# Bidirectional state-space scan and windowed attention, gated, normalised and projected

A Trainium2 kernel in Tile, and a series of changes to it. Each change is traced through the code, then its result is given.

The kernel projects normalised inputs with matmuls whose operands are split into `hi` and `lo` parts, then runs a convolution and a two-direction block scan for each of two groups. For each group the skip term is stored to the DRAM scratch `yb_d`, the backward loop adds its terms there by accumulating DMA, and the forward loop adds its own. `gate_y` multiplies the finished y by `zt`, stores it to `y_d` and leaves partial sums of squares, which `add_sums` reduces by matmul with `ones` into `ssq`; `rsqrt` turns these into `rs_s`. The attention loop then runs 32 steps while `feed` interleaves matmuls from `outputs` on the tensor engine, and `pe` keeps those matmuls in trace order. Data dependencies and slot releases are tracked by the framework, and pools with a few slots per tag bound how far work can run ahead.

## The inputs

The reference program's inputs, by name, type and shape:

~~~text
x: float32 [1, 1024, 1024]
norm_in_g: float32 [1024]
w_in: float32 [1024, 5152]
conv_w: float32 [5, 1536]
conv_b: float32 [1536]
dt_bias: float32 [2, 16]
a_log: float32 [2, 16]
d_skip: float32 [16]
ssd_norm_g: float32 [1024]
rel_bias: float32 [32, 16]
sink: float32 [16]
attn_norm_g: float32 [1024]
w_out: float32 [1, 2048, 1024]
final_norm_g: float32 [1024]
~~~

## The kernel

This version passes the check below. Parts that the changes do not touch are left out, as marked.

~~~python
from contextlib import ExitStack
import numpy as np
import concourse.bass as bass
import concourse.tile as tile
from concourse import bass_utils, mybir
from concourse.masks import make_identity
from concourse._compat import with_exitstack
F32 = mybir.dt.float32
F32R = mybir.dt.float32r
AF = mybir.ActivationFunctionType
ALU = mybir.AluOpType
PSUM = bass.MemoryType.PSUM
P = 128
S = 1024
D = 1024
NSB = S // P
NKB = D // P
H2 = S // 2
NG = 2
HPG = 8
NH = 16
NKV = 4
EPS = 1e-6
NEG = -1e30
XBC0, Z0, Q0, K0, GA0 = 0, 12, 20, 28, 30
NBLK = 38
# ... lines 27 to 45 left out
):
    nc = tc.nc
    V, A, G, T = nc.vector, nc.scalar, nc.gpsimd, nc.tensor
    def scratch(name, shape, dt):
        if dbg is not None and name in dbg:
            return dbg[name]
        return tc.dram_tile(shape, dt, name=name)
# ... lines 53 to 65 left out
    def pool(stack, name, bufs=1, **kw):
        return stack.enter_context(
            tc.tile_pool(name=name, bufs=bufs, reuse_waits="tile", **kw))
    const = pool(ctx, "const", side="left")
    psum = pool(ctx, "psum", space=PSUM)
    def bank(tag):
        return psum.tile([P, 512], F32, tag=tag, name=tag,
                         bufs={"mm": 3, "t": 2, "s": 2, "y": 1}[tag])
    prm_sb = const.tile([P, 96], F32, name="prm_sb")
# ... lines 75 to 77 left out
    ident = const.tile([P, P], F32, name="ident")
    make_identity(nc, ident)
    nhalf = const.tile([P, 16], F32, name="nhalf")
    G.memset(nhalf, -0.5)
    ones = const.tile([P, P], F32, name="ones")
    G.memset(ones, 1.0)
    cw = prm_sb[:, 8:80]
    dt = const.tile([P, 2, NSB, NH], F32, name="dt")
    ncs = const.tile([P, 2, NSB, NH], F32, name="ncs")
    wst = const.tile([P, 2, NSB, NH], F32, name="wst")
    dec = const.tile([P, 2, NSB, NH], F32, name="dec")
    ssq = const.tile([P, NG, NSB], F32, name="ssq")
    snk = const.tile([P, NH // 2], F32, name="snk")
    nsnk = const.tile([P, NH // 2], F32, name="nsnk")
    def load_parameters():
        nc.sync.dma_start(out=prm_sb, in_=prm)
    def rsqrt(dst, src, scale, eps):
        n = src.shape[1]
        V.tensor_scalar(out=dst, in0=src, scalar1=scale, scalar2=eps, op0=ALU.mult, op1=ALU.add)
        return G.tensor_tensor(out=dst, in0=dst, in1=nhalf[:, 0:n], op=ALU.pow)
    def in_line(line, trace):
        with ExitStack() as st:
            for ins in line.values():
                st.enter_context(tc.issue_after(ins.ins))
            ins = trace()
        line[str(ins.ins.engine)] = ins
        return ins
# ... lines 105 to 107 left out
    hhi = [hp.tile([P, NKB, H2], F32R, name=f"hhi{i}") for i in range(2)]
    hlo = [hp.tile([P, NKB, H2], F32R, name=f"hlo{i}") for i in range(2)]
    nsplit = [0]
    def load_split(src, shape, wpool, tag="w", eng=None):
        raw = wpool.tile(shape, F32, tag=tag + "raw", name=tag + "raw", bufs=1 if tag != "w" else 3)
        nc.sync.dma_start(out=raw, in_=src)
        hi = wpool.tile(shape, F32R, tag=tag + "hi", name=tag + "hi")
        lo = wpool.tile(shape, F32R, tag=tag + "lo", name=tag + "lo")
        A.activation(out=hi, in_=raw, func=AF.Copy)
        nsplit[0] += 1
        eng = eng or (G if nsplit[0] % 3 == 0 else V)
        eng.tensor_tensor(out=lo, in0=raw, in1=hi.bitcast(F32), op=ALU.subtract)
        return hi, lo
    def proj_steps(ps, ws, sh, cols=slice(0, H2)):
        hi, lo = ws
        n = 0
        for kb in range(NKB):
            for l, r in ((hi, hhi), (hi, hlo), (lo, hhi)):
                yield T.matmul(ps, lhsT=l[:, kb, :], rhs=r[sh][:, kb, cols],
                               start=(n == 0), stop=(n == 3 * NKB - 1))
                n += 1
    def proj_half(ws, sh):
        ps = bank("mm")
        for _ in proj_steps(ps, ws, sh):
            pass
        return ps
    def proj_T(blk):
        if blk in early:
            return early.pop(blk)
        ws = load_split(w_blk[blk], [P, NKB, P], wp)
        return [proj_half(ws, sh) for sh in range(2)]
# ... lines 139 to 143 left out
    def group_tiles():
        return (gp.tile([P, S], F32, tag="BT", name="BT"), gp.tile([P, S], F32, tag="CT", name="CT"),
                [gp.tile([P, NSB, P], F32R, tag=f"Bk{i}", name=f"Bk{i}") for i in range(2)], gp.tile([P, NSB, 512], F32, tag="xk", name="xk"))
# ... lines 147 to 150 left out
    def rows(t, src, n):
        nc.sync.dma_start(out=t, in_=bass.AP(tensor=src.tensor, offset=src.offset, ap=[[0, P], [1, n]]))
        return t
    def small_tables():
        both = rows(s1.tile([P, NH], F32, name="sink2"), sink, NH), rows(s1.tile([P, NH], F32, name="dsk2"), d_skip, NH)
        dtb = rows(s1.tile([P, 32], F32, name="dtb"), dt_bias, 32)
        Ab = rows(s1.tile([P, 32], F32, name="Ab"), a_log, 32)
        rb = s1.tile([64, NH], F32, name="rb")
        G.memset(rb, NEG)
        nc.sync.dma_start(out=rb[0:32], in_=rel_bias)
        dsk = gp.tile([P, NH // 2], F32, name="dsk")
        msk = gp.tile([P, 2, P], F32, name="msk")
        nc.sync.dma_start(out=msk, in_=c_tri)
        return both, dtb, Ab, rb, dsk, msk
    xts = [cp.tile([P, S + 4], F32, tag="pad", name="xt0")[:, 0:D]]
    xts += [tiles[3][:, 2 * i:2 * i + 2, :].rearrange("p b e -> p (b e)") for i in range(4)]
    xts += [cp.tile([P, S + 4], F32, tag="pad", name="xt5")[:, 0:D], tiles[1], tiles[0]]
    raw = {}
    for sb, xt in enumerate(xts):
# ... lines 170 to 172 left out
        if sb in (1, 3):
            blk = XBC0 + 7 + sb
            raw[blk] = wp.tile([P, NKB, P], F32, tag="wraw", name="wraw", bufs=3)
            nc.sync.dma_start(out=raw[blk], in_=w_blk[blk])
    whi = s1.tile([P, NKB, 288], F32R, tag="wvhi", name="wvhi")
    wlo = s1.tile([P, NKB, 288], F32R, tag="wvlo", name="wvlo")
    wvraw = s1.tile([P, NKB, 288], F32, tag="wvraw", name="wvraw")
# ... lines 180 to 182 left out
    line = {}
    def ordered(trace):
        return in_line(line, trace)
    def split_first(blk):
        hi = wp.tile([P, NKB, P], F32R, tag="whi", name="whi")
        lo = wp.tile([P, NKB, P], F32R, tag="wlo", name="wlo")
        ordered(lambda: A.activation(out=hi, in_=raw[blk], func=AF.Copy))
        for k in (slice(0, 4), slice(4, 8)):
            ordered(lambda: G.tensor_tensor(out=lo[:, k], in0=raw[blk][:, k], in1=hi[:, k].bitcast(F32), op=ALU.subtract))
        pre[blk] = hi, lo
    sq, rt = {}, {}
    def square(i):
        junk = cp.tile([P, D], F32, tag="acc", name="junk")
        sq[i] = ss = s1.tile([P, 1], F32, tag="ss", name="ss", bufs=8)
        if i % 2 == 0:
            ordered(lambda: V.tensor_tensor_reduce(out=junk, in0=xts[i], in1=xts[i], scale=1.0, scalar=0.0,
                                                   op0=ALU.mult, op1=ALU.add, accum_out=ss))
        else:
            ordered(lambda: A.activation(out=junk, in_=xts[i], func=AF.Square, accum_out=ss))
    def root(i):
        rt[i] = rs = s1.tile([P, 1], F32, tag="rs", name="rs", bufs=8)
        ordered(lambda: V.tensor_scalar(out=rs, in0=sq[i], scalar1=1.0 / D, scalar2=EPS, op0=ALU.mult, op1=ALU.add))
        ordered(lambda: G.tensor_tensor(out=rs, in0=rs, in1=nhalf[:, 0:1], op=ALU.pow))
    def scale(i):
        ordered(lambda: V.tensor_scalar(out=xts[i], in0=xts[i], scalar1=rt[i], scalar2=None, op0=ALU.mult))
    tbanks = {}
    def turn(i):
        q, j = divmod(i, 2)
        if j == 0:
            tbanks[q] = [bank(t) for t in ("mm t s y", "t s t s", "t s t s", "t s y t")[q].split()]
        for kb in range(NKB):
            o = (kb // 4) * 256 + j * P
            ordered(lambda: T.transpose(tbanks[q][kb % 4][:, o:o + P], xts[i][:, kb * P:(kb + 1) * P], ident))
    def pad_tile():
        pad = cp.tile([P, S + 4], F32, tag="pad", name="pad")
        G.memset(pad[:, 0:2], 0.0)
        G.memset(pad[:, S + 2:S + 4], 0.0)
        return pad
# ... lines 221 to 276 left out
    def conv(blk, dst):
# ... lines 278 to 281 left out
        acc = cp.tile([P, S], F32, tag="acc", name="acc")
# ... lines 283 to 291 left out
    def to_tokens(src, dst, lo=None):
        for sh in range(2):
            ps = bank("t")
            for j in range(4):
                c = sh * 4 + j
                T.transpose(ps[:, j * P:(j + 1) * P], src[:, c * P:(c + 1) * P], ident)
            c = slice(sh * 4, (sh + 1) * 4)
            pv = ps.rearrange("p (c e) -> p c e", c=4)
            A.activation(out=dst[:, c, :], in_=pv, func=AF.Copy)
            if lo is not None:
                V.tensor_tensor(out=lo[:, c, :], in0=pv, in1=dst[:, c, :].bitcast(F32), op=ALU.subtract)
    def conv_bc(g, BT, CT, Bk):
        conv(8 + g, BT)
        to_tokens(BT, *Bk)
        conv(10 + g, CT)
    conv_bc(0, *tiles[:3])
    with s1c:
        A.activation(out=Ab, in_=Ab, func=AF.Exp)
        tri = msk
        dtr = s1.tile([P, NSB, 32], F32, name="dtr")
        for sb in range(NSB):
# ... lines 313 to 321 left out
            vt = s1.tile([P, NKV, 2, 64], F32R, tag="vt", name="vt", bufs=2)
# ... lines 323 to 328 left out
        t1 = s1.tile([P, 256], F32, name="t1")
        t2 = s1.tile([P, 256], F32, name="t2")
        t3 = s1.tile([P, 256], F32, name="t3")
# ... lines 332 to 342 left out
        av = s1.tile([P, 2, NSB, NH], F32, name="av")
# ... lines 344 to 353 left out
        for d in range(2):
            T.matmul(ps[:, d * P:(d + 1) * P], lhsT=av[:, d].rearrange("p c h -> p (c h)"),
                     rhs=tri[:, d, :], start=True, stop=True)
        csT = s1.tile([P, 2, P], F32, name="csT")
        V.tensor_copy(csT, ps[:, 0:256].rearrange("p (d l) -> p d l", d=2))
        nc.sync.dma_start(out=cs_d.rearrange("d c l -> c d l"), in_=csT)
        esT = s1.tile([P, 2, P], F32, name="esT")
        A.activation(out=esT, in_=csT, func=AF.Exp)
        for d in range(2):
            for a in range(2):
                r = es_d[d, 4 * a:4 * a + 1, :]
                nc.sync.dma_start(out=bass.AP(tensor=r.tensor, offset=r.offset, ap=[[HPG * P, NG * NSB], [P, 4], [1, P]]),
                                  in_=esT[a:P:2, d, :])
        ps = bank("t")
# ... lines 368 to 371 left out
        ps = bank("t")
        T.matmul(ps[:, 0:256], lhsT=ones, rhs=av.rearrange("p d c h -> p (d c h)"), start=True, stop=True)
        A.activation(out=dec.rearrange("p d c h -> p (d c h)"), in_=ps[:, 0:256], func=AF.Exp)
        V.tensor_tensor(out=t1, in0=ps[:, 0:256], in1=cf, op=ALU.add)
# ... lines 376 to 378 left out
        hot = s1.tile([33, 512], F32, name="hot")
        nc.sync.dma_start(out=hot, in_=c_hot)
        ps = bank("t")
        T.matmul(ps[0:NH, :], lhsT=rb[0:33, :], rhs=hot, start=True, stop=True)
        vec = s1.tile([NH, 512], F32, name="vec")
        V.tensor_copy(vec, ps[0:NH, :])
# ... lines 385 to 387 left out
    def gate_half(dst):
        def finish(sh, ps):
            th = ev.tile([P, H2], F32, tag="hi", name="gth")
            A.activation(out=th, in_=ps, func=AF.Tanh, scale=0.5)
            zt = ev.tile([P, H2], F32, tag="lo", name="gz")
            V.scalar_tensor_tensor(out=zt, in0=th, scalar=1.0, in1=ps, op0=ALU.add, op1=ALU.mult)
            nc.sync.dma_start(out=dst[:, sh * H2:(sh + 1) * H2], in_=zt)
        return finish
    def qk_half(store, scale):
        def finish(sh, ps):
            hi = ev.tile([P, H2], F32R, tag="hi", name="qhi")
            lo = ev.tile([P, H2], F32R, tag="lo", name="qlo")
            A.activation(out=hi, in_=ps, func=AF.Copy, scale=scale)
            V.scalar_tensor_tensor(out=lo, in0=ps, scalar=scale, in1=hi.bitcast(F32),
                                   op0=ALU.mult, op1=ALU.subtract)
            store(0, sh, hi.bitcast(F32))
            store(1, sh, lo.bitcast(F32))
        return finish
    def store_k(b):
        def store(i, sh, t):
            (nc.sync if i else nc.scalar).dma_start(out=k_d[i, 2 * b:2 * b + 2].rearrange("h d s -> (h d) s")[:, sh * H2:(sh + 1) * H2], in_=t)
        return store
    def store_q(b):
        def store(i, sh, t):
            for j in range(2):
                (nc.sync if i else nc.scalar).dma_start(out=q_d[b // 2, i, :, 8 * sh:8 * sh + 8, 2 * (b % 2) + j, :],
                                  in_=t[j * 64:(j + 1) * 64, :].rearrange("d (c q) -> d c q", q=64))
        return store
    PRE, QUOTA, FIRST, RB = 1, 20, 2, 3
    FORWARD = ((1, 1), (1, 1), (0, 1), (1, 1), (1, 1), (0, 1), (1, 1), (1, 1))
    STEP = "q0 q1 f4 t1 s f3 t2 f4 q2 f3 t0 f4 q3 w1 g f4 w2 s f4 w0 c"
# ... lines 419 to 426 left out
    def fetch():
        n = split[0] + len(raws)
        if n < len(chores) and len(raws) < RB:
            kb, c = chores[n]
            raw = yp.tile([P, 512], F32, tag="oraw", name="oraw", bufs=RB)
            nc.sync.dma_start(out=raw, in_=w_out[kb * P:(kb + 1) * P, c:c + 512])
            raws.append(raw)
# ... lines 434 to 449 left out
    def chores_up_to(n):
        while split[0] < n:
            chore()
    def projections():
        def half(ws, sh, finish):
            ps = bank("mm")
            yield from proj_steps(ps, ws, sh)
            finish(sh, ps)
            yield None
# ... lines 459 to 471 left out
    def fill(n):
        while n:
            if next(left) is None:
                n -= 1
    sp = pool(ssd, "sp", bufs=2, side="right")
    def hb(t, d, c, g):
        return t[:, d, c, g * HPG:(g + 1) * HPG]
    def bc(t, n):
        return t.unsqueeze(2).broadcast_to([P, HPG, n])
    def v3(t):
        return t.rearrange("p (h d) -> p h d", h=HPG)
    KB = 5
    kvs, qts, kv_pools = {}, {}, []
    def load_kv(kv, hf):
        b0, p = 3 * hf, kv_pools[kv % 2]
        khh = p.tile([P, KB * P], F32R, tag="khh", name="khh", bufs=1)
        kll = p.tile([P, KB * P], F32R, tag="kll", name="kll", bufs=1)
        for t, hl in ((khh, 0), (kll, 1)):
            for half in range(2):
                nc.sync.dma_start(out=t[half * 64:(half + 1) * 64, :].bitcast(F32),
                                  in_=k_d[hl, kv, :, b0 * P:(b0 + KB) * P])
        bias = p.tile([P, 2, 320], F32, tag="bias", name="bias", bufs=1)
        for h in range(4):
            r = rep_d[kv * 4 + h, 0:1, 127:447]
            nc.sync.dma_start(out=bias[(h % 2) * 64:(h % 2 + 1) * 64, h // 2, :],
                              in_=bass.AP(tensor=r.tensor, offset=r.offset, ap=[[511, 64], [1, 320]]))
        vt = p.tile([P, KB, P], F32R, tag="vt", name="vt", bufs=1)
        nc.sync.dma_start(out=vt.bitcast(F32), in_=v_d[kv, b0:b0 + KB].rearrange("b t c -> t b c"))
        kvs[kv, hf] = khh, kll, vt, bias
    def load_q(kv, qb):
        qt = kv_pools[0].tile([P, 2, 4, 64], F32R, tag="qt", name="qt", bufs=3)
        nc.sync.dma_start(out=qt.rearrange("p s h q -> p (s h q)").bitcast(F32),
                          in_=q_d[kv, :, :, 2 * qb:2 * qb + 2].rearrange("i d s h q -> (i d) (s h q)"))
        qts[kv, qb] = qt
    sums = []
    def gate_y(g, c, behind, p=None):
        zt = (p or sp).tile([P, 4, P], F32, tag="zt", name="zt", bufs=1)
        yg = yp.tile([P, 512], F32, tag="y", name="y", bufs=3) if p else sp.tile([P, 512], F32, tag="yg", name="yg", bufs=1)
        with ExitStack() as st:
            if behind is not None:
                st.enter_context(tc.issue_after(behind.ins))
            nc.sync.dma_start(out=yg, in_=yb_d[g, c])
            nc.sync.dma_start(out=zt, in_=z_d[g * 4:(g + 1) * 4, :, c * P:(c + 1) * P].rearrange("b p s -> p b s"))
        y2 = zt.rearrange("p b s -> p (b s)")
        G.tensor_tensor(out=yg, in0=yg, in1=y2, op=ALU.mult)
        A.activation(out=y2, in_=yg, func=AF.Square)
        nc.scalar.dma_start(out=y_d[g, c], in_=yg)
        G.tensor_tensor(out=y2[:, 0:256], in0=y2[:, 0:256], in1=y2[:, 256:512], op=ALU.add)
        sqs = y2[:, 0:P] if p else sp.tile([P, P], F32, tag="sqs", name="sqs", bufs=6)
        G.tensor_tensor(out=sqs, in0=y2[:, 0:P], in1=y2[:, P:256], op=ALU.add)
        sums.append((g, c, sqs))
    def add_sums(order=lambda trace: trace(), count=4):
        ps = bank("t")
        todo = sums[:count]
        del sums[:count]
        for i, (g, c, t) in enumerate(todo):
            order(lambda: T.matmul(ps[:, i:i + 1], lhsT=t, rhs=ones[:, 0:1], start=True, stop=True))
        g, c, t = todo[0]
        V.tensor_copy(ssq[:, g, c:c + count], ps[:, 0:count])
    for g in range(NG):
        if g > 0:
            tiles = group_tiles()
            conv_bc(g, *tiles[:3])
        BT, CT, Bk, xk = tiles
        for b in range(4):
            cv = cp.tile([P, S], F32, tag="acc", name="cv")
            th = conv(4 * g + b, cv)
            A.activation(out=th, in_=cv, func=AF.Copy, scale=dsk[:, 4 * g + b:4 * g + b + 1])
            skip = nc.sync.dma_start(out=yb_d[g, :, :, b * P:(b + 1) * P].rearrange("c p l -> p c l"),
                              in_=th.rearrange("p (c l) -> p c l", c=NSB))
            to_tokens(cv, xk[:, :, b * P:(b + 1) * P])
            if g > 0:
                gate_y(g - 1, b, skip)
        if g == NG - 1:
            cpc.close()
            kv_pools.append(pool(ctx, "kvp", side="left"))
        def weighted(c, d):
            xd = sp.tile([P, 512], F32, tag="xd", name="xd")
            G.tensor_tensor(out=v3(xd), in0=v3(xk[:, c, :]), in1=bc(hb(wst, d, c, g), 64), op=ALU.mult)
            xh = sp.tile([P, 512], F32R, tag="xh", name="xh", bufs=1)
            xl = sp.tile([P, 512], F32R, tag="xl", name="xl", bufs=1)
            A.activation(out=xh, in_=xd, func=AF.Copy)
            V.tensor_tensor(out=xl, in0=xd, in1=xh.bitcast(F32), op=ALU.subtract)
            return xh, xl, xh
        def advance(Sold, c, d):
            ps = bank("s")
            for i, (b, x) in enumerate(zip((Bk[0], Bk[0], Bk[1]), weighted(c, d))):
                T.matmul(ps, lhsT=b[:, c, :], rhs=x, start=i == 0, stop=i == 2)
            Sn = sp.tile([P, 512], F32, tag="S", name=f"S{d}")
            if Sold is None:
                A.activation(out=Sn, in_=ps, func=AF.Copy)
            else:
                G.tensor_tensor(out=v3(Sn), in0=v3(Sold), in1=bc(hb(dec, d, c, g), 64), op=ALU.mult)
                V.tensor_tensor(out=Sn, in0=Sn, in1=ps, op=ALU.add)
            return Sn
        def y_off(Sx, c, d, dst):
            et = sp.tile([P, 4, P], F32, tag="et", name="et")
            r = es_d[d, c * NH + g * HPG:c * NH + g * HPG + 1, :]
            for a in range(2):
                last = nc.sync.dma_start(out=et[a * 64:(a + 1) * 64].rearrange("p b l -> p (b l)"),
                                  in_=bass.AP(tensor=r.tensor, offset=r.offset + a * 4 * P, ap=[[0, 64], [1, 4 * P]]))
            ps = bank("s")
            for b in range(4):
                T.matmul(ps[:, b * P:(b + 1) * P], lhsT=Sx[:, b * P:(b + 1) * P],
                         rhs=CT[:, c * P:(c + 1) * P], start=True, stop=True)
            V.tensor_tensor(out=dst, in0=ps, in1=et.rearrange("p b l -> p (b l)"), op=ALU.mult)
            return last
        Sb = None
        for c in range(NSB - 1, -1, -1):
            if Sb is not None:
                yo = sp.tile([P, 512], F32, tag="yo", name="yo", bufs=3)
                skip = y_off(Sb, c, 1, yo)
                G.dma_start(out=yb_d[g, c], in_=yo, accum_op=ALU.add)
            if c > 0:
                Sb = advance(Sb, c, 1)
            if g > 0 and c >= 4:
                gate_y(g - 1, 11 - c, skip)
            if g > 0 and c == 2:
                add_sums()
            fill(1)
        Sf = None
        def scores(c):
            cb = []
            for d in range(2):
                t = sp.tile([P, HPG, P], F32, tag=f"cb{d}", name=f"cb{d}", bufs=2)
# ... lines 597 to 601 left out
            T.matmul(ps[:, 0:P], lhsT=BT[:, c * P:(c + 1) * P], rhs=CT[:, c * P:(c + 1) * P],
                     start=True, stop=True)
            CB = sp.tile([P, 2, P], F32, tag="CB", name="CB")
            for d in range(2):
                V.tensor_tensor(out=CB[:, d, :], in0=ps[:, 0:P], in1=msk[:, d, :], op=ALU.mult)
            E, F = cb
            M = sp.tile([P, HPG, P], F32, tag="M", name="M")
# ... lines 609 to 618 left out
                            in1=bc(hb(dt, 1, c, g), P), op=ALU.mult)
            V.tensor_tensor(out=M, in0=M, in1=F, op=ALU.add)
            V.tensor_tensor(out=M, in0=M, in1=E, op=ALU.mult)
            return M
        Mn = scores(0)
        for c in range(NSB):
            M = Mn
            if c < NSB - 1:
                Mn = scores(c + 1)
            yb = sp.tile([P, 512], F32, tag="yo", name="yb", bufs=3)
            if Sf is not None:
                y_off(Sf, c, 0, yb)
            fill(FORWARD[c][0])
            py = bank("y")
            for h in range(HPG):
                a = h % 2 * 64
                T.matmul(py[a:a + 64, h // 2 * P:(h // 2 + 1) * P], lhsT=xk[:, c, h * 64:(h + 1) * 64],
                         rhs=M[:, h, :], start=True, stop=True)
            if Sf is None:
                A.activation(out=yb, in_=py, func=AF.Copy)
            else:
                V.tensor_tensor(out=yb, in0=py, in1=yb, op=ALU.add)
            G.dma_start(out=yb_d[g, c], in_=yb, accum_op=ALU.add)
            if c < NSB - 1:
                Sf = advance(Sf, c, 0)
            if c == 3 and sums:
                add_sums()
            if g == NG - 1 and c == 4:
                load_kv(0, 0)
                load_q(0, 0)
                load_q(0, 1)
            fill(FORWARD[c][1])
    ssd.close()
    rs_s = const.tile([P, NG, NSB], F32, name="rs_s")
    rsqrt(rs_s[:, 0], ssq[:, 0], 1.0 / 512, 4 * EPS)
    gated = [0]
    GATES = (2, 4, 6, 8, 10, 12, 14, 16)
    accs, stored = [], set()
    WAIT = object()
    def new_acc(sb):
        if sb < 6:
            t = wp.tile([P, D], F32, tag=("wraw", "whi", "wlo")[sb // 2], name="acc", bufs=(3, 2, 2)[sb // 2])
            accs.append([t[:, 0:H2], t[:, H2:D]])
        else:
            accs.append([ev.tile([P, H2], F32, tag=("hi", "lo")[sb - 6], name="acc") for _ in range(2)])
        for dh, t in enumerate(accs[sb]):
            nc.sync.dma_start(out=t, in_=x[sb * P:(sb + 1) * P, dh * H2:(dh + 1) * H2])
    def outputs():
        def load_y(src):
            t = yp.tile([P, 512], F32, tag="y", name="y", bufs=3)
            nc.sync.dma_start(out=t, in_=src)
            return t
        def parts(t):
            hi = yp.tile([P, 512], F32R, tag="yh", name="yh")
            lo = yp.tile([P, 512], F32R, tag="yl", name="yl")
            A.activation(out=hi, in_=t, func=AF.Copy)
            G.tensor_tensor(out=lo, in0=t, in1=hi.bitcast(F32), op=ALU.subtract)
            return hi, lo
        def products(ps, y, kbs, dh, first, last, cols=slice(0, 512)):
            n = 0
            for j, kb in enumerate(kbs):
                hi, lo = wout[kb]
                for l, r in ((y[0], hi), (y[1], hi), (y[0], lo)):
                    yield T.matmul(ps[:, cols], lhsT=l[:, j * P:(j + 1) * P],
                                   rhs=r[:, dh * 512 + cols.start:dh * 512 + cols.stop],
                                   start=first and n == 0, stop=last and n == 3 * len(kbs) - 1)
                    n += 1
        todo = [(g, sb) for g in range(NG) for sb in range(NSB)]
        raw = load_y(y_d[todo[0]])
        nxt = None
        for i, (g, sb) in enumerate(todo):
            if sb == 0:
                allowed[0] = 8 * g + 16
                chores_up_to(8 * g + 8)
            y = nxt or parts(raw)
            assert i + 1 < NSB + gated[0] or i + 1 == len(todo)
            raw = load_y(y_d[todo[i + 1]]) if i + 1 < len(todo) else None
            nxt = None
            if g == 0:
                new_acc(sb)
            for dh in range(2):
                if dh == 1 and raw is not None:
                    nxt = parts(raw)
                ps = bank("mm")
                yield from products(ps, y, range(4 * g, 4 * g + 4), dh, True, True)
                a = accs[sb][dh]
                V.scalar_tensor_tensor(out=a, in0=ps, scalar=rs_s[:, g, sb:sb + 1], in1=a,
                                       op0=ALU.mult, op1=ALU.add)
                yield None
        rs_a = const.tile([P, NSB], F32, name="rs_a")
        fg = at.tile([P, D], F32, name="fg", bufs=1)
        nc.sync.dma_start(out=fg, in_=bass.AP(tensor=fin_g.tensor, offset=fin_g.offset, ap=[[0, P], [1, D]]))
        junk = at.tile([P, H2], F32, name="junk", bufs=1)
        allowed[0] = 32
        chores_up_to(32)
        for sb in range(NSB):
            while sb // 4 not in stored:
                yield WAIT
            if sb % 4 == 0:
                ps = bank("t")
                for j in range(4):
                    m = T.matmul(ps[:, j:j + 1], lhsT=sqa[:, sb + j, :], rhs=ones[:, 0:1], start=True, stop=True)
                yield m
                rsqrt(rs_a[:, sb:sb + 4], ps[:, 0:4], 1.0 / D, 4 * EPS)
            pss = [bank("mm") for _ in range(2 if sb < NSB - 1 else 3)]
            fin = accs[sb]
            ss = yp.tile([P, 3], F32, tag="fss", name="fss")
            def piece(i, dh, c0, c1):
                a = fin[dh][:, c0:c1]
                V.scalar_tensor_tensor(out=a, in0=pss[i][:, c0:c1], scalar=rs_a[:, sb:sb + 1], in1=a,
                                       op0=ALU.mult, op1=ALU.add)
                A.activation(out=junk[:, 0:c1 - c0], in_=a, func=AF.Square, accum_out=ss[:, i:i + 1])
            cuts = [(0, 0, 512), (1, 0, 512)] if sb < NSB - 1 else [(0, 0, 512), (1, 0, 256), (1, 256, 512)]
            ys = []
            for part in range(2):
                ys.append(parts(load_y(o_d[sb, part])))
                for dh, c0, c1 in cuts if sb < NSB - 1 else []:
                    yield from products(pss[dh], ys[part], range(8 + 4 * part, 12 + 4 * part), dh,
                                        part == 0, part == 1)
            for i, (dh, c0, c1) in enumerate(cuts):
                if sb == NSB - 1:
                    for part in range(2):
                        yield from products(pss[i], ys[part], range(8 + 4 * part, 12 + 4 * part), dh,
                                            part == 0, part == 1, slice(c0, c1))
                piece(i, dh, c0, c1)
            rs = yp.tile([P, 1], F32, tag="frs", name="frs")
            V.tensor_tensor(out=rs, in0=ss[:, 0:1], in1=ss[:, 1:2], op=ALU.add)
            if sb < NSB - 1:
                rsqrt(rs, rs, 1.0 / D, EPS)
                for dh in range(2):
                    c = slice(dh * H2, (dh + 1) * H2)
                    V.scalar_tensor_tensor(out=fin[dh], in0=fin[dh], scalar=rs, in1=fg[:, c], op0=ALU.mult, op1=ALU.mult)
                    nc.sync.dma_start(out=out[sb * P:(sb + 1) * P, c], in_=fin[dh])
            else:
                V.tensor_scalar(out=rs, in0=rs, scalar1=1.0 / D, scalar2=EPS, op0=ALU.mult, op1=ALU.add)
                V.scalar_tensor_tensor(out=rs, in0=ss[:, 2:3], scalar=1.0 / D, in1=rs, op0=ALU.mult, op1=ALU.add)
                G.tensor_tensor(out=rs, in0=rs, in1=nhalf[:, 0:1], op=ALU.pow)
# ... lines 756 to 763 left out
    fill(PRE)
    yp = pool(ctx, "yp", bufs=2, side="left")
    sqp = pool(ctx, "sqp", side="right")
    sqa = sqp.tile([P, NSB, P], F32, name="sqa")
    at = pool(ctx, "at", bufs=2, side="right")
    kv_pools.append(at)
    pending = []
    tail = [None]
    def pe(trace):
        with ExitStack() as st:
            if tail[0] is not None:
                st.enter_context(tc.issue_after(tail[0].ins))
            ins = trace()
        if ins is not None and ins is not WAIT:
            tail[0] = ins
        return ins
    def feed(n):
        nonlocal left
        while n > 0:
            try:
                r = pe(lambda: next(left))
            except StopIteration:
                if done_proj:
# ... lines 787 to 789 left out
                continue
            if r is WAIT:
                return
            n -= r is not None
    done_proj = []
    vzs = [[at.tile([P, KB, P], F32R, name=f"vz{j}{i}", bufs=1) for i in range(2)] for j in range(2)]
# ... lines 796 to 798 left out
    lgs = [at.tile([P, 2, 640], F32, name=f"lg{i}", bufs=1) for i in range(2)]
    halves = {}
    def half_tiles(kv, hf):
        nm = sqp.tile([P, 16], F32, tag="nm", name="nm", bufs=2)
        sm = sqp.tile([P, 16], F32, tag="sm", name="sm", bufs=2)
        og = sqp.tile([P, 4, 2, P], F32, tag="og", name="og", bufs=2)
        return nm, sm, og
    class Step:
        def __init__(self, kv, qb):
# ... lines 808 to 811 left out
            if qb % 4 == 0:
                halves[kv, qb // 4] = half_tiles(kv, qb // 4)
                for half, t in enumerate(vzs[kv % 2]):
                    h = slice(half * 64, (half + 1) * 64)
                    nc.sync.dma_start(out=t[h].bitcast(F32),
                                      in_=v_d[kv, self.b0:self.b0 + KB, h].rearrange("b t c -> t b c"))
            self.nm, self.sm = halves[kv, qb // 4][:2]
            self.lo, self.hi = lo, hi = qb > 0, qb < NSB - 1
            self.groups = [[(256, 384 if lo else 320)],
                           [(0, 128, 0, qb - 1)] * lo + [(128, 256, 0, qb)],
                           [(384, 512, 1, qb)] + [(512, 640, 1, qb + 1)] * hi]
            self.tr = {}
        def logits(self, k):
            kv, qb = self.kv, self.qb
            khh, kll, vt, bias = kvs[kv, self.hf]
            hp, sub = divmod(k, 2)
            sk = slice(2 * kv + hp, 2 * kv + hp + 1)
            f0, f1 = 64 * sub, 64 * sub + 320
            c0, c1 = (128, 384) if qb == 0 else (0, 256) if qb == NSB - 1 else (f0, f1)
            d0, d1 = max(f0, c0), min(f1, c1)
            k0 = (qb - 1 - self.b0) * P + c0
# ... lines 833 to 835 left out
            for i, kt in enumerate((khh, kll)):
                pe(lambda: T.matmul(ps[:, 0:c1 - c0], lhsT=self.qt[:, sub, 2 * hp:2 * hp + 2, :],
                                    rhs=kt[:, k0:k0 + c1 - c0], start=(i == 0), stop=(i == 1)))
            l = self.lg[:, hp, 320 * sub + d0 - f0:320 * sub + d1 - f0]
# ... lines 840 to 843 left out
        def transpose(self, i):
            group = self.groups[i]
            ps = bank("t" if i else "mm")
            n, w = 256 * len(group), max(g[1] - g[0] for g in group)
            for j, g in enumerate(group):
                for hp in range(2):
                    pe(lambda: T.transpose(ps[0:g[1] - g[0], j * 256 + hp * P:j * 256 + (hp + 1) * P],
                                           self.lg[:, hp, g[0]:g[1]], ident))
            tag, cols, bufs = ("m", 256, 1) if i == 0 else ("", 512, 3)
            ph = at.tile([P, cols], F32R, tag="ph" + tag, name="ph", bufs=bufs)
            pl = at.tile([P, cols], F32R, tag="pl" + tag, name="pl", bufs=bufs)
# ... lines 855 to 857 left out
        def weigh(self, i):
# ... lines 859 to 862 left out
            if i > 0:
                prods = [(g[2], vt[:, g[3] - b0, :], j * 256) for j, g in enumerate(self.groups[i])]
            else:
                prods = [(0, vz[0][0:P if self.lo else 64, qb + 1 - b0, :], 0)] if self.hi else []
                prods += [(1, vz[1][:, qb - 1 - b0, :], 0)] if self.lo else []
            for n, (sub, v, c) in enumerate(prods):
                for j, r in enumerate(self.tr[i]):
                    pe(lambda: T.matmul(self.po[:, sub * 256:(sub + 1) * 256], lhsT=v,
                                        rhs=r[0:v.shape[0], c:c + 256],
                                        start=i == 1 and n == 0 and j == 0,
                                        stop=i == 0 and n == len(prods) - 1 and j == 1))
        def collect(self):
            pov = self.po.rearrange("p (s b a q) -> p b s a q", s=2, b=2, a=2)
            c = self.qb % 4
            og = halves[self.kv, self.hf][2][:, c].rearrange("p b (s q) -> p b s q", s=2)
            A.activation(out=og[0:64], in_=pov[64:128, :, :, 0, :], func=AF.Copy)
            A.activation(out=og[64:128], in_=pov[0:64, :, :, 1, :], func=AF.Copy)
            V.tensor_tensor(out=og[0:64], in0=pov[0:64, :, :, 0, :], in1=og[0:64], op=ALU.add)
            V.tensor_tensor(out=og[64:128], in0=pov[64:128, :, :, 1, :], in1=og[64:128], op=ALU.add)
    def gate(kv, hf):
# ... lines 883 to 888 left out
        gt = sqp.tile([P, 2, H2], F32, tag="gt", name="gt", bufs=1)
        nc.sync.dma_start(out=gt, in_=ga_d[2 * kv:2 * kv + 2, :, hf * H2:(hf + 1) * H2].rearrange("b p s -> p b s"))
        ps = bank("t")
        pe(lambda: T.transpose(ps[0:16, 0:P], sm, ident))
        rdt = sqp.tile([16, P], F32, tag="rdt", name="rdt")
        A.activation(out=rdt, in_=ps[0:16, 0:P], func=AF.Copy)
        nc.gpsimd.dma_start(out=rd_d[kv, hf].rearrange("a i q -> i a q"), in_=rdt.rearrange("i (a q) -> i a q", a=2))
        rdb = sqp.tile([P, 2, H2], F32, tag="rdb", name="rdb", bufs=1)
# ... lines 897 to 906 left out
        if kv == 0:
            G.tensor_tensor(out=sq, in0=gt[:, 0, :], in1=gt[:, 1, :], op=ALU.add)
        else:
            G.tensor_tensor(out=sq, in0=sq, in1=gt[:, 0, :], op=ALU.add)
            G.tensor_tensor(out=sq, in0=sq, in1=gt[:, 1, :], op=ALU.add)
        pending.append((kv, hf, og))
    def store():
        kv, hf, og = pending.pop()
        nc.gpsimd.dma_start(out=o_d[4 * hf:4 * hf + 4, kv // 2, :, (kv % 2) * 256:(kv % 2 + 1) * 256].rearrange("c p s -> p c s"),
                     in_=og.rearrange("p c j s -> p c (j s)"))
        if kv == NKV - 1:
            stored.add(hf)
    steps = [(kv, 4 * hf + c) for hf in range(2) for kv in range(NKV) for c in range(4)]
    cur = Step(*steps[0])
    for k in range(4):
        cur.logits(k)
        feed(FIRST)
    done = None
    total = sum(int(t[1:]) for t in STEP.split() if t[0] == "f")
    for n, (kv, qb) in enumerate(steps):
        if qb % 4 == 1 and n + 3 < len(steps):
            load_kv(steps[n + 3][0], steps[n + 3][1] // 4)
        if n + 2 < len(steps):
            load_q(*steps[n + 2])
        nxt = Step(*steps[n + 1]) if n + 1 < len(steps) else None
        if n - 2 in GATES:
            add_sums(pe, 1)
        if n in GATES:
            gate_y(NG - 1, GATES.index(n), None, sqp)
            gated[0] += 1
        if n in (10, 18):
            c = slice(0, 4) if n == 10 else slice(4, 8)
            rsqrt(rs_s[:, 1, c], ssq[:, 1, c], 1.0 / 512, 4 * EPS)
        fed = part = 0
        for t in STEP.split():
            arg = int(t[1:] or 0)
            if t[0] == "f":
                part += arg
                feed(QUOTA * part // total - fed)
                fed = QUOTA * part // total
            elif t[0] == "q" and nxt:
                nxt.logits(arg)
            elif t[0] == "t":
                cur.transpose(arg)
            elif t[0] == "w":
# ... lines 952 to 954 left out
            elif t[0] == "s":
                chore()
            elif t[0] == "g" and done:
                gate(*done)
                done = None
        if pending and qb % 4 == 2:
            store()
        if qb % 4 == 3:
# ... lines 963 to 967 left out
def _constants():
# ... lines 969 to 974 left out
    for i in range(511):
        rel = i - 255
        n = abs(rel)
        row = 32 if n > 128 else int((steps <= n).sum()) + (16 if rel > 0 else 0)
        hot[row, i] = 1.0
    return tri, hot
def _layout(inputs):
    w = np.asarray(inputs["w_in"])
    cols = lambda a, n: w[:, a:a + n]
    blk = np.concatenate([cols(1024, 1536), cols(0, 1024), cols(2592, 1024), cols(3616, 256), cols(4128, 1024)], 1)
    blk = np.ascontiguousarray(blk.reshape(NKB, P, NBLK, P).transpose(2, 1, 0, 3))
    vdt = np.concatenate([cols(2560, 32), cols(3872, 256)], 1)
    vdt = np.ascontiguousarray(vdt.reshape(NKB, P, 288).transpose(1, 0, 2))
    pk = lambda n: np.asarray(inputs[n]).reshape(-1, P).T
    cwb = np.concatenate([np.asarray(inputs["conv_w"]), np.asarray(inputs["conv_b"])[None]], 0)
    cwb = cwb.reshape(6, 12, P).transpose(2, 1, 0).reshape(P, 72)
    prm = np.ascontiguousarray(np.concatenate([pk("norm_in_g"), cwb, pk("ssd_norm_g"), pk("attn_norm_g")], 1))
    tri, hot = _constants()
    c = lambda n: np.ascontiguousarray(np.asarray(inputs[n]))
    return {
        "x": c("x").reshape(S, D), "w_blk": blk, "w_vdt": vdt, "w_out": c("w_out").reshape(2 * D, D),
# ... lines 996 to 998 left out
def kernel(**inputs):
# ... lines 1000 to 1005 left out
    for name, a in _layout(inputs).items():
        arrays[f"in_{name}_dram"] = a
        args.append(nc.dram_tensor(f"in_{name}_dram", a.shape, _mybir.dt.from_np(a.dtype), kind="ExternalInput").ap())
    args.append(nc.dram_tensor("out_0_dram", (S, D), _mybir.dt.float32, kind="ExternalOutput").ap())
    with _tile.TileContext(nc, schedule_with_timeline_sim=True) as tc:
        kernel_body(tc, *args)
    r = _run(nc, [arrays], core_ids=[0])
    return r.results[0]["out_0_dram"].reshape(1, S, D)
~~~

## The check

Each version is built for the chip and then run in the instruction-level simulator with its race detector on. The run must end, and the outputs must be finite and agree with the reference within bounds. A version can fail by a data race (a PSUM bank conflict among them), a semaphore race, a deadlock, NaN or inf, wrong values, a read of memory that it has not written, or a refusal by the build. The simulator fills memory that was never written with NaN and refuses most reads of bytes that still belong to an earlier tile. Tile gives a tile its slot at its first write; tiles of one tag take their slots in the order in which the code first writes them, while other ready work may be reordered; a deadlock over slots is found when the kernel is built.

## Change 1, to the kernel above

~~~diff
--- before.py
+++ after.py
@@ -504,30 +504,31 @@
                           in_=q_d[kv, :, :, 2 * qb:2 * qb + 2].rearrange("i d s h q -> (i d) (s h q)"))
         qts[kv, qb] = qt
     sums = []
-    def gate_y(g, c, behind, p=None):
-        zt = (p or sp).tile([P, 4, P], F32, tag="zt", name="zt", bufs=1)
-        yg = yp.tile([P, 512], F32, tag="y", name="y", bufs=3) if p else sp.tile([P, 512], F32, tag="yg", name="yg", bufs=1)
+    def gate_y(g, c, behind, yb=None):
+        zt = sp.tile([P, 4, P], F32, tag="zt", name="zt", bufs=1)
+        yg = sp.tile([P, 512], F32, tag="yg", name="yg", bufs=1)
+        y2 = sp.tile([P, 512], F32, tag="y2", name="y2", bufs=1)
         with ExitStack() as st:
             if behind is not None:
                 st.enter_context(tc.issue_after(behind.ins))
-            nc.sync.dma_start(out=yg, in_=yb_d[g, c])
+            if yb is None:
+                nc.sync.dma_start(out=yg, in_=yb_d[g, c])
             nc.sync.dma_start(out=zt, in_=z_d[g * 4:(g + 1) * 4, :, c * P:(c + 1) * P].rearrange("b p s -> p b s"))
-        y2 = zt.rearrange("p b s -> p (b s)")
-        G.tensor_tensor(out=yg, in0=yg, in1=y2, op=ALU.mult)
+        G.tensor_tensor(out=yg, in0=yg if yb is None else yb, in1=zt.rearrange("p b s -> p (b s)"), op=ALU.mult)
         A.activation(out=y2, in_=yg, func=AF.Square)
         nc.scalar.dma_start(out=y_d[g, c], in_=yg)
         G.tensor_tensor(out=y2[:, 0:256], in0=y2[:, 0:256], in1=y2[:, 256:512], op=ALU.add)
-        sqs = y2[:, 0:P] if p else sp.tile([P, P], F32, tag="sqs", name="sqs", bufs=6)
+        sqs = sp.tile([P, P], F32, tag="sqs", name="sqs", bufs=6)
         G.tensor_tensor(out=sqs, in0=y2[:, 0:P], in1=y2[:, P:256], op=ALU.add)
         sums.append((g, c, sqs))
-    def add_sums(order=lambda trace: trace(), count=4):
+    def add_sums():
         ps = bank("t")
-        todo = sums[:count]
-        del sums[:count]
+        todo = sums[:4]
+        del sums[:4]
         for i, (g, c, t) in enumerate(todo):
-            order(lambda: T.matmul(ps[:, i:i + 1], lhsT=t, rhs=ones[:, 0:1], start=True, stop=True))
+            T.matmul(ps[:, i:i + 1], lhsT=t, rhs=ones[:, 0:1], start=True, stop=True)
         g, c, t = todo[0]
-        V.tensor_copy(ssq[:, g, c:c + count], ps[:, 0:count])
+        V.tensor_copy(ssq[:, g, c:c + 4], ps[:, 0:4])
     for g in range(NG):
         if g > 0:
             tiles = group_tiles()
@@ -628,31 +629,38 @@
             yb = sp.tile([P, 512], F32, tag="yo", name="yb", bufs=3)
             if Sf is not None:
                 y_off(Sf, c, 0, yb)
+            if g == NG - 1:
+                if Sf is None:
+                    nc.sync.dma_start(out=yb, in_=yb_d[g, c])
+                else:
+                    G.dma_start(out=yb, in_=yb_d[g, c], accum_op=ALU.add)
             fill(FORWARD[c][0])
             py = bank("y")
             for h in range(HPG):
                 a = h % 2 * 64
                 T.matmul(py[a:a + 64, h // 2 * P:(h // 2 + 1) * P], lhsT=xk[:, c, h * 64:(h + 1) * 64],
                          rhs=M[:, h, :], start=True, stop=True)
-            if Sf is None:
+            if Sf is None and g < NG - 1:
                 A.activation(out=yb, in_=py, func=AF.Copy)
             else:
                 V.tensor_tensor(out=yb, in0=py, in1=yb, op=ALU.add)
-            G.dma_start(out=yb_d[g, c], in_=yb, accum_op=ALU.add)
+            if g < NG - 1:
+                G.dma_start(out=yb_d[g, c], in_=yb, accum_op=ALU.add)
             if c < NSB - 1:
                 Sf = advance(Sf, c, 0)
-            if c == 3 and sums:
-                add_sums()
+            if g == NG - 1:
+                gate_y(g, c, None, yb)
+                if c in (3, 6):
+                    add_sums()
             if g == NG - 1 and c == 4:
                 load_kv(0, 0)
                 load_q(0, 0)
                 load_q(0, 1)
             fill(FORWARD[c][1])
+    add_sums()
     ssd.close()
     rs_s = const.tile([P, NG, NSB], F32, name="rs_s")
-    rsqrt(rs_s[:, 0], ssq[:, 0], 1.0 / 512, 4 * EPS)
-    gated = [0]
-    GATES = (2, 4, 6, 8, 10, 12, 14, 16)
+    rsqrt(rs_s.rearrange("p g c -> p (g c)"), ssq.rearrange("p g c -> p (g c)"), 1.0 / 512, 4 * EPS)
     accs, stored = [], set()
     WAIT = object()
     def new_acc(sb):
@@ -691,7 +699,6 @@
                 allowed[0] = 8 * g + 16
                 chores_up_to(8 * g + 8)
             y = nxt or parts(raw)
-            assert i + 1 < NSB + gated[0] or i + 1 == len(todo)
             raw = load_y(y_d[todo[i + 1]]) if i + 1 < len(todo) else None
             nxt = None
             if g == 0:
@@ -929,14 +936,6 @@
         if n + 2 < len(steps):
             load_q(*steps[n + 2])
         nxt = Step(*steps[n + 1]) if n + 1 < len(steps) else None
-        if n - 2 in GATES:
-            add_sums(pe, 1)
-        if n in GATES:
-            gate_y(NG - 1, GATES.index(n), None, sqp)
-            gated[0] += 1
-        if n in (10, 18):
-            c = slice(0, 4) if n == 10 else slice(4, 8)
-            rsqrt(rs_s[:, 1, c], ssq[:, 1, c], 1.0 / 512, 4 * EPS)
         fed = part = 0
         for t in STEP.split():
             arg = int(t[1:] or 0)
~~~

The change moves the gating of the last group's y from the attention steps into the forward loop, reading it from `yb` in SBUF, and computes `rs_s` in one call. Two things are to be checked: whether all eight pending `sqs` tiles can get their six slots without a cycle through `add_sums`, and whether `yb` holds skip, backward and forward terms exactly once when `gate_y` reads it.

In group 1, four `gate_y` calls in the conv loop and four at backward `c` 7 to 4 make eight `sqs` tiles for `bufs=6`. Tiles seven and eight wait for the first two, which `add_sums` at `c == 2` reads. Four entries remain; forward `c` 0 to 3 adds four, and the last two wait for the oldest two, read by the call at `c` 3. The call at `c` 6 finds seven entries and reads the oldest four; the call after the loop takes the final four. Each matmul needs only an older `sqs`, `ones` and a `"t"` bank, so none depends on the waiting tile and no circle closes.

`yb_d[1, c]` receives skip by plain DMA and, for `c` 6 to 0, one backward accumulation. At `c` 0 the sync DMA loads that into `yb`; later, `y_off` writes `yb` and `G.dma_start(out=yb, in_=yb_d[g, c], accum_op=ALU.add)` adds it. `V.tensor_tensor` then adds `py` once. Tracked accesses to `yb_d` order the backward accumulation before the load, and those to `yb` order all of these before the multiplication in `gate_y`. The store back is limited to `g < NG - 1`, so each term enters once.

Verdict: it passes the check.

Result: the version passed the check.

## Change 2, on top of change 1

~~~diff
--- before.py
+++ after.py
@@ -640,7 +640,7 @@
                 a = h % 2 * 64
                 T.matmul(py[a:a + 64, h // 2 * P:(h // 2 + 1) * P], lhsT=xk[:, c, h * 64:(h + 1) * 64],
                          rhs=M[:, h, :], start=True, stop=True)
-            if Sf is None and g < NG - 1:
+            if Sf is None:
                 A.activation(out=yb, in_=py, func=AF.Copy)
             else:
                 V.tensor_tensor(out=yb, in0=py, in1=yb, op=ALU.add)
~~~

The change makes the first forward block of every group, the last included, write `yb` by an activation copy of `py` instead of adding `py` to `yb`. Two things are to be checked: whether the copy into `yb` is ordered after the DMA from `yb_d[g, c]`, and whether `yb` still contains the skip and backward terms when `gate_y` multiplies it by `zt`.

In group 1 at `c` 0, `nc.sync.dma_start(out=yb, in_=yb_d[g, c])` is traced before `A.activation(out=yb, in_=py, func=AF.Copy)`. Both write all 512 columns of the one tile, so the second is a tracked write after a write and waits for the DMA to complete. The order is fixed, and there is no race.

What the DMA brings is the skip, stored by the four `b` iterations, and the backward term, accumulated at backward `c` 0, where `Sb` is set. The activation has `py` as its only input and replaces every element. From then on `yb` holds the within-block product alone.

`gate_y(g, c, None, yb)` skips its own load because `yb` is given, and multiplies this remainder by `zt`. Hence `y_d[1, 0]`, 512 channels of tokens 0 to 127, lacks both terms, and its sum of squares in `ssq[:, 1, 0:1]` is taken from the same wrong vector. Blocks 1 to 7 have `Sf` set and keep the addition. The first 128 output rows come out wrong.

Verdict: it gives wrong values.

Result: the version gave wrong values.

~~~text
output 0 (1, 1024, 1024): relative error 1.044e-01 (under 2e-2 is asked for); farthest at (0, 98, 725): 0.6626960635185242 for 5.345261096954346
~~~

## Change 3, to the kernel above

~~~diff
--- before.py
+++ after.py
@@ -652,7 +652,7 @@
     rs_s = const.tile([P, NG, NSB], F32, name="rs_s")
     rsqrt(rs_s[:, 0], ssq[:, 0], 1.0 / 512, 4 * EPS)
     gated = [0]
-    GATES = (2, 4, 6, 8, 10, 12, 14, 16)
+    GATES = (2, 3, 5, 6, 7, 9, 10, 11)
     accs, stored = [], set()
     WAIT = object()
     def new_acc(sb):
~~~

The change moves seven of the eight `gate_y` calls in the attention loop to earlier steps, some of them adjacent, by new values in `GATES`. Two things are to be checked: whether each `zt` can get its single slot without a cycle through the later `add_sums` matmul in the `pe` order, and whether each half of `ssq[:, 1]` is complete before its `rsqrt` at steps 10 and 18.

With `p` given, `sqs = y2[:, 0:P]` is a view of `zt`, so column `c` holds the single slot until its matmul, two steps after its gate. Gates fall at steps 2, 3, 5, 6, 7, 9, 10, 11 and matmuls at the tops of steps 4, 5, 7, 8, 9, 11, 12, 13. At most two columns are open, so one `zt` waits, and its `yg` holds only one of three `"y"` slots.

A circle needs a product of `y_d[1, c + 1]` ahead of column `c`'s matmul in the `pe` order. `outputs` issues 24 matmuls per block, 192 for group 0 first; `feed` asks for 8 before the steps and 20 in each. Products of columns 1 to 7 thus start no earlier than steps 10, 11, 12, 14, 15, 16, 17. Columns 0 to 6 have their matmuls at steps 4, 5, 7, 8, 9, 11, 12, always earlier.

`add_sums(pe, 1)` takes the oldest entry and copies one column. Columns 0 to 3 reach `ssq` by step 8 and columns 4 to 7 by step 13, before the `rsqrt` calls at 10 and 18.

Verdict: it passes the check.

Result: the version passed the check.

## Change 4, on top of change 1

~~~diff
--- before.py
+++ after.py
@@ -657,10 +657,11 @@
                 load_q(0, 0)
                 load_q(0, 1)
             fill(FORWARD[c][1])
-    add_sums()
     ssd.close()
     rs_s = const.tile([P, NG, NSB], F32, name="rs_s")
-    rsqrt(rs_s.rearrange("p g c -> p (g c)"), ssq.rearrange("p g c -> p (g c)"), 1.0 / 512, 4 * EPS)
+    rsqrt(rs_s[:, 0], ssq[:, 0], 1.0 / 512, 4 * EPS)
+    gated = [0]
+    GATES = (2, 3, 5, 6, 7, 9, 10, 11)
     accs, stored = [], set()
     WAIT = object()
     def new_acc(sb):
~~~

The change removes the `add_sums` call before `ssd.close()`, narrows the `rsqrt` call to group 0, and defines `gated` and `GATES`. Two things are to be checked: whether the last four entries of `sums` still reach `ssq` wherever their values are needed, and whether `rs_s[:, 1]` is written before `outputs` uses it as a scalar.

Sixteen entries enter `sums`, eight per group. The `add_sums` calls at backward `c` 2 and at forward `c` 3 and 6 each take four, twelve in all. The removed call took the remaining four, columns 4 to 7 of group 1, so `ssq[:, 1, 4:8]` loses its write. That is a fault, but `rsqrt(rs_s[:, 0], ssq[:, 0], 1.0 / 512, 4 * EPS)` now reads only group 0, whose eight columns the first two calls fill. The unwritten half has lost its reader as well, so nothing stops there.

`rs_s` is a fresh tile of 16 columns. The version it starts from wrote all of them in one `rsqrt`; the narrowed call writes eight, and `rs_s[:, 1]` loses its writer. `gated` and `GATES` are Python values: the attention loop goes from `nxt = Step(` directly to `fed = part = 0`, with no gate between.

After eight blocks `outputs` reaches `(1, 0)`, where `V.scalar_tensor_tensor` takes `scalar=rs_s[:, g, sb:sb + 1]`. This reads bytes never written; a chip would scale group 1 by leftovers.

Verdict: it reads memory that it has not written, or goes out of bounds.

Result: the version read memory that it had not written, or went out of bounds.

~~~text
RuntimeError: Attempt to read data for sbuf tensor rs_s_4785 (id: 610) accessed memory that's uninitialized
~~~
